# A change to a kernel

A Trainium2 kernel in Tile. Each change is traced through the code before it is run; then its result is given, and at the end why.

## The inputs

From the reference program:

~~~python
D_MODEL = 1024
BATCH = 1
SEQ = 2048
DEPTH = 1
CHUNK = 64
MEM_LEN = 256
FOX_HEADS = 8
FOX_HEAD_DIM = 64
FOX_WIDTH = FOX_HEADS * FOX_HEAD_DIM
POOL_WIDTH = D_MODEL - FOX_WIDTH
POOL_WINDOWS = (2, 4, 8, 16)
POOL_GROUPS = len(POOL_WINDOWS)
POOL_GROUP_DIM = POOL_WIDTH // POOL_GROUPS
IN_COLS = 3 * FOX_WIDTH + POOL_WIDTH + FOX_HEADS
MEM_HEADS = 4
MEM_HEAD_DIM = 128
MEM_WIDTH = MEM_HEADS * MEM_HEAD_DIM
D_FF = ((-(-8 * D_MODEL // 3) + 255) // 256) * 256
Q_BLOCK = 128
EPS = 1e-6
kernel_name = "fox_pool_hybrid_encoder"
_drawn_inputs = setup_inputs
def setup_inputs(seed: int = 0) -> dict:
    key = jax.random.key(seed)
    ks = jax.random.split(key, 24)
    f32 = jnp.float32
    D = D_MODEL
    def nrm(k, shape, fan_in):
        return jax.random.normal(k, shape, f32) * (fan_in ** -0.5)
    def gain(k, shape):
        return 1.0 + 0.05 * jax.random.normal(k, shape, f32)
    return {
        "x": jax.random.normal(ks[0], (BATCH, SEQ, D), f32),
        "mem": jax.random.normal(ks[1], (BATCH, MEM_LEN, D), f32),
        "g_mix": gain(ks[2], (DEPTH, D)),
        "w_in": nrm(ks[3], (DEPTH, D, IN_COLS), D),
        "b_forget": 3.0 + 0.5 * jax.random.normal(ks[4], (DEPTH, FOX_HEADS), f32),
        "g_q_fox": gain(ks[5], (DEPTH, FOX_HEAD_DIM)),
        "g_k_fox": gain(ks[6], (DEPTH, FOX_HEAD_DIM)),
        "w_pool": nrm(ks[7], (DEPTH, POOL_GROUPS, POOL_GROUP_DIM, POOL_GROUP_DIM), POOL_GROUP_DIM),
        "pool_scale": gain(ks[8], (DEPTH, POOL_WIDTH)),
        "w_out": nrm(ks[9], (DEPTH, D, D), D),
        "g_mem_q": gain(ks[10], (DEPTH, D)),
        "g_mem_kv": gain(ks[11], (DEPTH, D)),
        "w_mem_q": nrm(ks[12], (DEPTH, D, MEM_WIDTH), D),
        "w_mem_kv": nrm(ks[13], (DEPTH, D, 2 * MEM_WIDTH), D),
        "g_q_mem": gain(ks[14], (DEPTH, MEM_HEAD_DIM)),
        "g_k_mem": gain(ks[15], (DEPTH, MEM_HEAD_DIM)),
        "w_mem_out": nrm(ks[16], (DEPTH, MEM_WIDTH, D), MEM_WIDTH),
        "g_ffn": gain(ks[17], (DEPTH, D)),
        "w_gate_up": nrm(ks[18], (DEPTH, D, 2 * D_FF), D),
        "w_down": nrm(ks[19], (DEPTH, D_FF, D), D_FF),
    }
def setup_inputs(seed=0):
    import zlib
    import numpy as np
    out = dict(_drawn_inputs(seed))
    spreads = {}
    factors = {'g_q_fox': 6.075,
     'g_k_fox': 5.966,
     'g_mem_q': 8.0,
     'g_mem_kv': 8.0,
     'g_q_mem': 8.0,
     'g_k_mem': 8.0,
     'g_ffn': 8.0}
    for name, (base, spread) in spreads.items():
        noise = np.random.default_rng([zlib.crc32(name.encode()), seed]).standard_normal(out[name].shape)
        drawn = base * np.exp(spread * noise) if base else spread * noise
        out[name] = __import__('jax').numpy.asarray(drawn.astype(out[name].dtype))
    for name, factor in factors.items():
        out[name] = (out[name] * factor).astype(out[name].dtype)
    return out
~~~

## The kernel

This version passes the check below. Parts that the changes do not touch are left out, as marked.

~~~python
from contextlib import ExitStack
import concourse.bass as bass
import concourse.tile as tile
from concourse import mybir
from concourse.masks import make_identity
from concourse._compat import with_exitstack
F32 = mybir.dt.float32
F32R = mybir.dt.float32r
AF = mybir.ActivationFunctionType
ALU = mybir.AluOpType
AX = mybir.AxisListType
PSUM = bass.MemoryType.PSUM
DRAM = bass.MemoryType.DRAM
P = 128
S = 2048
D = 1024
KD = D // P
NT = S // P
# ... lines 19 to 26 left out
FF = 2816
NF = FF // P
EPS = 1e-6
BIG = 3.0e38
# ... lines 31 to 34 left out
def block_kernel(ctx: ExitStack, tc: tile.TileContext, x, xT, memT, cols, rows, w_qkvf, w_p, w_pool, w_out,
                 w_mem_q, w_mem_kv, w_mem_out, w_gu, w_down, g_ffn_row, out):
# ... lines 37 to 39 left out
    act, dve, pool, pe, sp = nc.scalar, nc.vector, nc.gpsimd, nc.tensor, nc.sync
    def opened(stack, name, bufs=1, **kw):
# ... lines 42 to 56 left out
    def rsqrt(outp, ms, inv_n=None):
        if inv_n is not None:
            pool.tensor_scalar(out=ms, in0=ms, scalar1=inv_n, scalar2=EPS, op0=ALU.mult, op1=ALU.add)
# ... lines 60 to 64 left out
    dr = opened(ctx, "dr", space=DRAM)
# ... lines 66 to 82 left out
    def more_constants():
        dve.tensor_copy(identr[:], ident[:])
        dve.tensor_scalar(out=gqf, in0=gqf, scalar1=-(DH ** -0.5), scalar2=None, op0=ALU.mult)
        dve.tensor_scalar(out=gqm[:], in0=gq_mem, scalar1=P ** -0.5, scalar2=None, op0=ALU.mult)
    rstd = cst.tile([P, NT], F32, name="rstd")
    qkT = [[dr.tile([H // 2, P, S], F32, name=f"qkT{n}{c}") for c in "hl"] for n in range(2)]
    vd = dr.tile([H, P, NT, P], F32, name="vd")
    cd = dr.tile([P, P], F32, name="cd")
    ld = [dr.tile([P, 4], F32, name=f"ld{n}") for n in range(4 * H)]
    mkvd = dr.tile([4, P, 1024], F32, name="mkvd")
    catT = [dr.tile([FOXW, 512], F32, name=f"catT{n}") for n in range(4)]
    h1d = [dr.tile([P, D], F32, name=f"h1d{n}") for n in range(NT)]
    h2d = [dr.tile([P, D], F32, name=f"h2d{n}") for n in range(NT)]
    wod = [dr.tile([P, D], F32, name=f"wod{n}") for n in range(NG)]
    wqd = [dr.tile([2, P, MW], F32, name=f"wqd{n}") for n in range(KD)]
    xTk = xT.rearrange("(k p) t -> p k t", p=P)
    B = 256
# ... lines 100 to 108 left out
    class Slots:
        def __init__(self, pl, shape, name, n):
            self.pl, self.shape, self.name = pl, shape, name
            self.free = list(range(n))
        def take(self, dt):
            n = self.free.pop(0)
# ... lines 115 to 117 left out
    def x_load(b, src=xTk, qs=range(4)):
        while len(xlow) > 4:
            xsl.free.append(xlow.pop(0))
        tiles = []
        for q in qs:
            n, raw = xsl.take(F32)
            sp.dma_start(raw[:], src[:, 2 * q:2 * q + 2, b * B:(b + 1) * B])
            tiles.append((n, raw))
        return tiles
    def x_split(tiles, qs=range(4), *after):
        for q in qs:
# ... lines 129 to 133 left out
            xsl.free.append(n)
            xlow.append(m)
            tiles[q] = hi, lo
    def x_part(tiles, k):
        return tuple(t_[:, k % 2] for t_ in tiles[k // 2])
    def x_parts(tiles):
        return tuple(zip(*(x_part(tiles, k) for k in range(KD))))
    def split_gain(hi, lo, raw, gain):
        act.activation(hi, raw, AF.Copy, scale=gain)
        dve.scalar_tensor_tensor(out=lo, in0=raw, scalar=gain, in1=f(hi), op0=ALU.mult, op1=ALU.subtract)
    def split(hi, lo, raw, gain=None, eng=None):
# ... lines 145 to 154 left out
    with ExitStack() as c0:
# ... lines 156 to 162 left out
        def row_stat(i):
            ms = xp.tile([P, 1], F32, tag="ms", name="ms", bufs=2)
            row = xrows.pop(i)[:]
            act.activation(row, row, AF.Square, scale=1.0 / 32.0, accum_out=ms[:])
            rsqrt(rstd[:, i:i + 1], ms[:])
        def mem_square(q, raw):
            sq = zp.tile([P, 4, P], F32, tag="st", name="msq", bufs=4)[:].rearrange("p a c -> p (a c)")
            act.activation(sq, raw.rearrange("p a c -> p (a c)"), AF.Square, scale=1.0 / 32.0)
            msq.append(sq)
# ... lines 172 to 201 left out
        def split_kv(k):
            t_ = slab(k % 3, dt=F32R)
            hi, lo = t_[:, :2 * MW], t_[:, 2 * MW:]
# ... lines 205 to 212 left out
        def split_w_in(k):
# ... lines 214 to 217 left out
            wsl.free.append(n)
# ... lines 219 to 270 left out
        mkv = [t_[:, a] for t_ in mks_ for a in range(2)]
        mkh, mkl = (t_.rearrange("p (h m) -> p h m", h=MH) for t_ in mkv[:2])
        mvh, mvl = (t_.rearrange("p (m c) -> p m c", m=2) for t_ in mkv[2:])
        mks, msk = ([zp.tile([P, MH, P], F32, tag="st", name="mks", bufs=4) for _ in range(2)] for _ in range(2))
        for m in range(2):
            act.activation(mks[m][:].rearrange("p h d -> p (h d)"), kv[m][0][:], AF.Copy, scale=mr[:, m:m + 1])
# ... lines 277 to 280 left out
        def mem_key_norms():
            for m in range(2):
# ... lines 283 to 287 left out
                dve.tensor_tensor(out=mks[m][:], in0=mks[m][:], in1=rk[:].unsqueeze(2).to_broadcast([P, MH, P]),
                                  op=ALU.mult)
# ... lines 290 to 298 left out
        with ExitStack() as c1:
# ... lines 300 to 307 left out
            def scaled(i, zps):
                z = slab(i % 2)
                for n in zps:
                    act.activation(z[:, ZC[n]:ZC[n + 1]], zps[n][:], AF.Copy, scale=rstd[:, i:i + 1])
# ... lines 312 to 321 left out
            def normed_heads(i, z):
# ... lines 323 to 331 left out
                act.activation(qn, z[:, :1024], AF.Square, scale=0.125)
# ... lines 333 to 337 left out
            def gained_heads(z, qn, rq):
                qf = qn.rearrange("p (h d) -> p h d", d=DH)
                qa = qn.rearrange("p (a h d) -> p a h d", a=2, h=H)
                dve.tensor_tensor(out=qf, in0=z[:, :1024].rearrange("p (h d) -> p h d", d=DH),
                                  in1=rq[:].unsqueeze(2).to_broadcast([P, 2 * H, DH]), op=ALU.mult)
                rows_ = slab(2)[:, :1024]
                done = dve.tensor_tensor(out=rows_.rearrange("p (a h d) -> p a h d", a=2, h=H), in0=qa,
                                         in1=gqs[:].unsqueeze(2).to_broadcast([P, 2, H, DH]), op=ALU.mult)
# ... lines 346 to 348 left out
            def to_heads(i, zr, qs):
                rows_, done = zr
                for q in qs:
# ... lines 352 to 357 left out
                    for to, t_ in zip(qkT[q], (hi, lo)):
                        sp.dma_start(to[:, :, i * P:(i + 1) * P].rearrange("e p t -> p e t"), f(t_[:]))
# ... lines 360 to 371 left out
            def load_w_p(k):
                if k < NPRE:
                    raw = zp.tile([P, 4, P], F32, tag="st", name="wpr", bufs=4)
                else:
                    if k == NPRE:
                        wprs.append(xp.tile([P, KD - NPRE, 4, P], F32, tag="xrow", name="wpr", bufs=1))
# ... lines 378 to 382 left out
            def stat_diag(b):
                diag = xp.tile([P, 2, P], F32, tag="xsq", name="diag", bufs=2)[:]
                for j in range(2):
                    dve.tensor_scalar(out=diag[:, j], in0=ident[:], scalar1=rstd[:, 2 * b + j:2 * b + j + 1],
                                      scalar2=None, op0=ALU.mult)
# ... lines 388 to 396 left out
            def columns(b, zs, rb, prev):
                pT = pt.tile([P, NG, HIS + B], F32, tag="pT", name="pT", bufs=2)
                if prev is None:
                    pool.memset(pT[:, :, :HIS], 0.0)
                else:
                    dve.tensor_copy(pT[:, :, :HIS], prev[:, :, B:B + HIS])
                per = NG // len(zs)
                for i, z in enumerate(zs):
                    dve.tensor_tensor(out=pT[:, per * i:per * i + per, HIS:], in0=z[:, :per],
                                      in1=rb.unsqueeze(1).to_broadcast([P, per, B]), op=ALU.mult)
                return pT
            def cumulated():
# ... lines 409 to 415 left out
                dve.scalar_tensor_tensor(out=e[:], in0=mn[:], scalar=2.0, in1=flv, op0=ALU.mult, op1=ALU.subtract)
                act.activation(e[:], e[:], AF.Exp)
                act.activation(e[:], e[:], AF.Ln, bias=ones[:, 0:1], scale=1.0)
# ... lines 419 to 438 left out
            def split_w_mem_q(n, raw):
                hi = zp.tile([P, 4, P], F32, tag="st", name="wqh", bufs=4)[:].rearrange("p a c -> p (a c)")
                split(hi.bitcast(F32R), raw.bitcast(F32R), raw, g_mem_q[:, n:n + 1])
                for a, t_ in enumerate((hi, raw)):
                    sp.dma_start(wqd[n][a], t_)
            NPRE = 6
# ... lines 445 to 447 left out
            for b in range(NB):
                hs, ls = x_parts(xt)
                for j in range(2):
# ... lines 451 to 463 left out
                    else:
# ... lines 465 to 471 left out
                        zps.update(project(i, j, hs, ls, range(1, 4)))
# ... lines 473 to 494 left out
            zs = [zpp.tile([P, 2, B], F32, tag="z", name="zp", bufs=4) for _ in range(NG)]
# ... lines 496 to 512 left out
            for g in range(NG):
                wop_raw.append(pt.tile([P, D], F32, tag="xr", name="wr", bufs=4))
# ... lines 515 to 520 left out
    def load_values(h):
        v = hp.tile([P, NT, P], F32R, tag="v", name="v", bufs=2)
# ... lines 523 to 536 left out
    with xstack:
# ... lines 538 to 557 left out
        def windows(b, pT):
            cur = pT
            mixed = pt.tile([P, NG, B], F32, tag="mixed", name="mixed")
            for st in range(NG):
# ... lines 562 to 564 left out
                dve.tensor_tensor(out=nx[:, st:, lead:], in0=cur[:, st:, lead:],
                                   in1=cur[:, st:, lead - sh:HIS + B - sh], op=ALU.add)
                dve.scalar_tensor_tensor(out=mixed[:, st], in0=nx[:, st, HIS:], scalar=1.0 / (2 * sh),
                                         in1=pT[:, st, HIS:], op0=ALU.mult, op1=ALU.subtract)
                if b == 0:
                    dve.tensor_tensor(out=mixed[:, st, :HIS], in0=nx[:, st, HIS:2 * HIS], in1=pinv[:, st],
                                      op=ALU.mult)
                    dve.tensor_tensor(out=mixed[:, st, :HIS], in0=mixed[:, st, :HIS], in1=pT[:, st, HIS:2 * HIS],
                                      op=ALU.subtract)
                cur = nx
# ... lines 575 to 582 left out
        def out_pool(b, mxh, mxl):
            for j in range(2):
                i = 2 * b + j
                ts = slice(j * P, (j + 1) * P)
                if b < NB - 1:
                    xr = pt.tile([P, D], F32, tag="xr", name="xr", bufs=4)[:]
                    sp.dma_start(xr, x[i * P:(i + 1) * P, :])
                else:
                    xr = x_last[:, j]
                for a in range(2):
# ... lines 593 to 597 left out
                    summed[:] = [dve.tensor_tensor(out=xr[:, as_], in0=ps[:], in1=xr[:, as_], op=ALU.add)]
                (pool if b < NB - 1 else sp).dma_start(h1d[i][:], xr)
        with in_order():
            mixed, mxs, wop = {}, {}, {}
            for n in range(NB + 2):
                if 0 < n < NB:
                    hs, ls = nxt
                    zs = [zpp.tile([P, 2, B], F32, tag="z", name="zp", bufs=4) for _ in range(2)]
# ... lines 606 to 624 left out
                if n == NB:
                    lstack.close()
                    hp = opened(hps, "hp")
                    x_last = hp.tile([P, 2, D], F32, tag="v", name="xr", bufs=2)
# ... lines 629 to 632 left out
                if n - 2 >= 0:
                    out_pool(n - 2, *mxs.pop(n - 2))
                if 0 <= n - 1 < NB:
                    mxs[n - 1] = mixed_parts(mixed.pop(n - 1))
# ... lines 637 to 653 left out
    def load_cat(i):
        c = (wdp.tile([P, NT, P], F32R, tag="wd", name="v", bufs=1) if i == 1 else
             hp.tile([P, NT, P], F32R, tag="v", name="v", bufs=2))
# ... lines 657 to 659 left out
        hi, lo, raw = cats[i][:3]
        dve.tensor_copy(hi, raw)
        sub_hi(lo, raw, hi)
    with ExitStack() as c0:
# ... lines 664 to 670 left out
        def later(n, fn):
            due.append([n, fn])
# ... lines 673 to 678 left out
        def row_tile(b, g, dt):
            n, w_ = f"s{b}g{g}", min(1024, 512 * (b + 1) - 1024 * g)
            t_ = spool.tile([P, 4 * w_ + 2], dt, tag=n, name=n, bufs=1)
            if dt == F32R:
                dve.memset(f(t_[:, 4 * w_:]), 0.0)
            return t_[:, :4 * w_].rearrange("p (q c) -> p q c", q=4)
        masks = {}
        def masked_row(n):
# ... lines 687 to 690 left out
            masks[n] = cm = hp.tile([P, 512], F32, tag="cm", name="cm", bufs=3)
            pool.affine_select(out=cm[:, :w_], in_=heads[h][3][:, 512 * b:512 * b + w_], pattern=[[-1, w_]],
                               compare_op=ALU.is_ge, fill=BIG, base=q * P, channel_multiplier=1)
        def score_items(unit):
            h, b = unit["u"]
            qs, kh, kl, cb, v = unit["head"]
# ... lines 697 to 700 left out
            for q in range(4):
                i = 4 * b + q
                n = (i + 1) * P
                s = [t_[:, q] for t_ in tiles]
                row = 16 * h + 4 * b + q
                cm = masks.pop(row)
                mx = tpool.tile([P, 5], F32, tag="mx", name="mx", bufs=8)
                for c in range(b + 1):
# ... lines 709 to 711 left out
                    for a, kk in enumerate((kh, kl)):
                        pe.matmul(ps[:, :w], lhsT=qs[:, i * P:(i + 1) * P], rhs=kk[:, cs],
                                  start=(a == 0), stop=(a == 1))
                    dve.tensor_tensor_reduce(out=s[c // 2][:, 512 * (c % 2):512 * (c % 2) + w], in0=ps[:, :w], in1=(cm[:, :w] if c == b else cb[:, cs]),
                                             scale=1.0, scalar=BIG, op0=ALU.add, op1=ALU.min, accum_out=mx[:, c:c + 1])
                    if c == b:
# ... lines 718 to 722 left out
                        def expo(s=s, l=l, q=q, ng=ng, n=n, g=0):
                            v_ = s[g][:, :min(1024, n - 1024 * g)]
                            unit["exps"][g].append(act.activation(v_, v_, AF.Exp, bias=ng, scale=-1.0,
# ... lines 726 to 745 left out
        def finish(unit, acc):
# ... lines 747 to 753 left out
            later(SCALE, lambda: scale(unit, fo))
        def scale(unit, fo):
            h, b = unit["u"]
            rows = P if h < H - 1 else DH
            pool.tensor_tensor(out=fo[:rows].rearrange("p (q t) -> p q t", q=4), in0=fo[:rows].rearrange("p (q t) -> p q t", q=4),
                               in1=unit["lb"][:rows].rearrange("p (t q) -> p q t", q=4), op=ALU.mult)
# ... lines 760 to 764 left out
        def value_items(unit):
            h, b = unit["u"]
            v = unit["head"][4]
# ... lines 768 to 770 left out
            state = dict(n=0)
# ... lines 772 to 777 left out
            def step(flush=False):
                for e_ in list(wait):
# ... lines 780 to 783 left out
            for j in range(nk):
# ... lines 785 to 790 left out
                for q in range(q0, 4):
                    t_ = turned(tp[:, q * P:(q + 1) * P], rows[:, q, j % 8 * P:(j % 8 + 1) * P])
                    if j % 8 == 0:
                        needs(t_, exps[q])
# ... lines 795 to 799 left out
                if nchunk[0] % SHARE == 0 and 0 < j < nk - 4 and not (h == H - 1 and b >= 2):
# ... lines 801 to 803 left out
                    pool.tensor_tensor(out=ph[:], in0=pf[:], in1=ones[:, 0:1].to_broadcast([P, 512]), op=ALU.mult)
# ... lines 805 to 808 left out
                wait.append([lag, (j, q0, ph, pl)])
# ... lines 810 to 816 left out
        units = [dict(u=(h, b)) for h in range(H) for b in range(NT // 4)]
        def halves(pl):
            t_ = [slab(n, pl, F32R) for n in range(4)]
            return [(t_[n // 4][:, n % 4 * 512:(n % 4 + 1) * 512], t_[2 + n // 4][:, n % 4 * 512:(n % 4 + 1) * 512])
                        for n in range(8)]
        def load_w_of():
            for n, (hi, lo) in enumerate(halves(hpa)):
# ... lines 824 to 827 left out
        def load_w_q():
            for n, (hi, lo) in enumerate(halves(hpb)):
# ... lines 830 to 833 left out
                if n == KD - 1:
                    last_parts.append(lambda hi=hi, lo=lo, n=n: split(hi, lo, f(lo), g_mem_q[:, n:n + 1]))
        def all_scores():
            for un in units:
# ... lines 838 to 844 left out
                un["head"] = heads[h]
# ... lines 846 to 870 left out
    def viewed(pl, tag, w, eng):
        v_ = pl.tile([P, w + 16], F32R, tag=tag, name=tag, bufs=1)
        eng.memset(f(v_[:, w:]), 0.0)
        return v_[:, :w]
    def turn(bank, src, n, hi, lo, gain=None, after=None):
        for q in range(0, n, 4):
            tp = bank()
            for e_ in range(4):
                if after is None:
                    pe.transpose(tp[:, e_], src[:, q + e_], ident[:])
                else:
                    needs(turned(tp[:, e_], src[:, q + e_]), after)
            if gain is None:
                act.copy(hi(q), tp[:])
                sub_hi(lo(q), tp[:], hi(q))
            else:
                act.activation(hi(q), tp[:], AF.Copy, scale=gain)
                dve.scalar_tensor_tensor(out=lo(q), in0=tp[:], scalar=gain, in1=f(hi(q)), op0=ALU.mult,
                                         op1=ALU.subtract)
    FT = 512
    hTd = [dr.tile([KD, P, FT], F32, name=f"hTd{n}") for n in range(S // FT)]
# ... lines 892 to 898 stand in the diff
    ops = {}
    def slab_op(op):
        n = SLABS.index(op)
        hi, lo = (slab(2 * (n % 2) + c, (hpa, hpb)[n // 2], F32R) for c in range(2))
        ops[op] = [(hi[:, j * FT:(j + 1) * FT], lo[:, j * FT:(j + 1) * FT]) for j in range(4)]
    def token_ops(ps_, j, raw, names, eng=dve):
        x11, x12, x21, x22 = raw
        for n, x_ in enumerate(raw):
            sp.dma_start(x_, hTd[2 * ps_ + n // 2][j + 4 * (n % 2)])
        tt = lambda o, p_, q_, op, e_=dve: e_.tensor_tensor(out=o, in0=p_, in1=q_, op=op)
        def put(nm, v):
            if nm in names:
                split(*ops[nm][j], v)
            elif nm in late_d:
                pool.dma_start(late_d[nm][j][:], v)
        put("x11", x11)
        put("x12", x12)
        put("x22", x22)
        tt(x22, x21, x22, ALU.add)
        tt(x21, x11, x21, ALU.subtract, eng)
        yield
        tt(x11, x22, x11, ALU.subtract)
        put("s2", x11)
        put("s1", x22)
        put("s3", x21)
        tt(x12, x12, x11, ALU.subtract, eng)
        put("s4", x12)
        yield
    LATE = 4
    def turn_normed(i, q, hn, tp, st, after=None):
        for e_ in range(4):
            src = hn[:, e_ * P:(e_ + 1) * P]
            if after is None:
                pe.transpose(tp[:, e_], src, ident[:])
            else:
                needs(turned(tp[:, e_], src), after)
        dve.tensor_tensor(out=st[:], in0=tp[:], in1=gffn[:, q:q + 4].unsqueeze(2).to_broadcast([P, 4, P]), op=ALU.mult)
        pool.dma_start(hTd[i // 4][q:q + 4, :, i % 4 * P:(i % 4 + 1) * P].rearrange("k p t -> p k t"), st[:])
    def raw_in_v(j):
        v = hp.tile([P, 4, FT], F32, tag="v", name="xraw", bufs=2)
        return [v[:, n] for n in range(4)]
    places = []
    def word_pair():
        if not places:
            places.extend(range(8))
        t_ = pair_place(places.pop(0))
        return t_[:, 0], t_[:, 1]
    def weights_raw(t, pl, tag):
        raw = pl.tile([P, KD, 2, P], F32, tag=tag, name="graw", bufs=2 if tag == "v" else 1)
        sp.dma_start(raw[:], w_gu[t].rearrange("p (k a c) -> p k a c", k=KD, a=2))
        return raw
    def weight_steps(raw, w, tie=(), pair=None):
        b = {(kh, a): raw[:, 4 * kh:4 * kh + 4, a] for kh in range(2) for a in range(2)}
        quad = lambda v: v.rearrange("p (k c) -> p k c", k=4)
        sum_ = lambda n: quad(hp.tile([P, FT], F32, tag="cm", name=n, bufs=3)[:])
        def put(nm, v):
            w[nm] = hi, lo = word_pair()
            needs(act.copy(quad(hi), v), *(tie if nm == "t2" else ()))
            sub_hi(quad(lo), v, quad(hi))
        def put_half(v, *names):
            parts = word_pair()
            n = len(names) * B
            hi, lo = (t_[:, :n].rearrange("p (k c) -> p k c", c=P) for t_ in parts)
            act.copy(hi, v)
            sub_hi(lo, v, hi)
            for m, nm in enumerate(names):
                w[nm] = tuple(t_[:, m * B:(m + 1) * B] for t_ in parts)
        sub = lambda o, p_, q_: dve.tensor_tensor(out=o, in0=p_, in1=q_, op=ALU.subtract)
        put("b11", b[0, 0])
        yield
        t1 = sum_("t1")
        sub(t1, b[0, 1], b[0, 0])
        t2 = sum_("t2")
        sub(t2, b[1, 1], t1)
        if pair is None:
            t4 = b[1, 0]
            sub(t4, b[1, 0], t2)
        else:
            t4 = b[0, 0]
            sub(t4, b[1, 0], t2)
            odd = b[1, 0]
            put_half(pair, "h11", "h21")
            both = sum_("ht")
            sub(both[:, :2], odd[:, :2], pair[:, :2])
            sub(both[:, 2:], odd[:, 2:], both[:, :2])
            put_half(both, "ht1", "ht2")
            sub(odd[:, :2], odd[:, 2:], odd[:, :2])
            put_half(odd, "ht3", "h22")
            sub(pair[:, 2:], pair[:, 2:], both[:, 2:])
            put_half(pair[:, 2:], "ht4")
        put("t2", t2)
        yield
        put("t1", t1)
        yield
        sub(b[0, 1], b[1, 1], b[0, 1])
        put("t3", b[0, 1])
        put("t4", t4)
        put("b22", b[1, 1])
        yield
    def weight_ops(raw, tie=(), pair=None):
        w = {}
        for _ in weight_steps(raw, w, tie, pair):
            pass
        return w
    wwp = opened(hps, "wwp")
# ... lines 1004 to 1007 left out
    with ExitStack() as c0:
# ... lines 1009 to 1036 left out
        def query(h1, first=False, row=None):
# ... lines 1038 to 1055 left out
            act.activation(junk, h1[:], AF.Square, scale=1.0 / 32.0, accum_out=ms[:])
# ... lines 1057 to 1061 left out
        def query_norm(r, hTh, hTl):
# ... lines 1063 to 1067 left out
            act.activation(mqt[:, :MW], ps[:], AF.Copy, scale=r[:])
            sq = hp.tile([P, MH, P], F32, tag="cm", name="mqsq", bufs=3)
# ... lines 1070 to 1074 left out
            done = pool.tensor_tensor(out=mq, in0=mq, in1=r4[:].unsqueeze(2).to_broadcast([P, MH, P]), op=ALU.mult)
# ... lines 1076 to 1081 left out
        def softmax(i, mqh, mql, late):
# ... lines 1083 to 1090 left out
            for h in range(MH):
                act.activation(pm[:, h], sc[:, h], AF.Exp, bias=ng[:, h:h + 1], scale=1.0, accum_out=l4[:, h:h + 1])
            dve.reciprocal(l4[:], l4[:])
            eng = dve if late else pool
            done = eng.tensor_tensor(out=pm, in0=pm, in1=l4[:].unsqueeze(2).to_broadcast([P, MH, MEM]), op=ALU.mult)
# ... lines 1096 to 1102 left out
        def mem_values(pTh, pTl):
            moh, mol = (pair_place(n)[:].rearrange("p a (h t) -> p (a h) t", t=B) for n in (5, 6))
            for h2 in range(2):
                mo = bigp.tile([P, 2, B], F32, tag="mo", name="mops", bufs=2)
                for e_ in range(2):
                    h = 2 * h2 + e_
# ... lines 1109 to 1111 left out
                act.copy(moh[:, 2 * h2:2 * h2 + 2], mo[:])
                sub_hi(mol[:, 2 * h2:2 * h2 + 2], mo[:], moh[:, 2 * h2:2 * h2 + 2])
            return moh, mol
        def mem_out(i, h1, mo, a):
# ... lines 1116 to 1122 left out
            if a == 1:
                pool.dma_start(h2d[i][:], h1[:])
# ... lines 1125 to 1130 left out
                act.activation(hn, h1[:], AF.Square, scale=1.0 / 32.0, accum_out=ms[:])
                r = tk.tile([P, 1], F32, tag="fr", name="fr", bufs=2)
                rsqrt(r[:], ms[:])
                done = act.activation(hn, h1[:], AF.Copy, scale=r[:])
                hns[i] = (hn, None) if last else (viewed(ptp, f"pm{i % 2}", D, pool), done)
        hns = {}
        def ffn_turn(i):
            hn, after = hns.pop(i)
            own = h1p.tile([P, KD, P], F32, tag="h1", name="hst", bufs=6) if i == NT - 5 else None
            for q in range(0, KD, 4):
                turn_normed(i, q, hn[:, q * P:(q + 4) * P], bigp.tile([P, 4, P], F32, tag="tp", name="tp2", bufs=2),
                            own[:, q:q + 4] if own is not None else hp.tile([P, 4, P], F32, tag="cm", name="hst", bufs=3),
# ... lines 1143 to 1147 left out
        tokens = lambda n: [next(todo, None) for _ in range(n)]
        with in_order(EN.SP):
# ... lines 1150 to 1160 left out
            mkh, mkl = (t_.rearrange("p (h m) -> p h m", h=MH) for t_ in mkv[:2])
            mvh, mvl = (t_.rearrange("p (m c) -> p m c", m=2) for t_ in mkv[2:])
            wm = {}
            for n in range(NT + 1):
                if n < NT:
                    mqd[n] = query_norm(*qd.pop(n))
                if n - 5 in hns and n < NT:
                    ffn_turn(n - 5)
                ahead = n < 4
                i = n + 2 if ahead else n + 1
                if i < NT and i not in h1s:
                    load_tile(i)
                    if not ahead:
# ... lines 1174 to 1178 left out
                elif n < 4:
                    for h in range(2 * n - 4, 2 * n - 2):
                        for a in range(2):
                            wm[h, a] = hi, lo = [w4.tile([P, 512], F32R, name=f"wm{h}{a}{c}") for c in "hl"]
                            raw = hp.tile([P, 512], F32, tag="cm", name="wmr", bufs=3)
# ... lines 1184 to 1186 left out
                if i % 2 == 1 and 0 <= i < NT:
                    mod[i // 2] = mem_values(*pts.pop(i // 2))
# ... lines 1189 to 1191 left out
                if n == NT:
                    head_raw = weights_raw(0, wdp, "wd")
# ... lines 1194 to 1196 left out
                if 0 <= i < NT:
                    pmd[i] = softmax(i, *qtd.pop(i), i >= NT - 3)
                i = n - 2
                if 0 <= i < NT:
                    if i % 2 == 0:
                        pts[i // 2] = [ptp.tile([P, MH, 2, B], F32R, tag=t, name=t, bufs=1) for t in ("pTh", "pTl")]
                    weights_tm(*pmd.pop(i), *pts[i // 2], i % 2)
# ... lines 1204 to 1206 left out
                if ahead:
# ... lines 1208 to 1212 left out
                if ahead:
                    out_fox(n + 2, 1)
                elif i < NT:
                    mem_out(i, h1s.pop(i), mod[i // 2], 1)
                if n < NT:
                    qtd[n] = query_t(*mqd.pop(n))
                if n >= NT - 1:
                    tokens(1)
            out_mem = lambda i, a: mem_out(i, h1s[i], mod[i // 2], a)
            out_mem(NT - 3, 0)
            tokens(1)
            weights_tm(*pmd.pop(NT - 1), *pts[NT // 2 - 1], 1)
            out_mem(NT - 3, 1)
            mod[NT // 2 - 1] = mem_values(*pts.pop(NT // 2 - 1))
            ffn_turn(NT - 5)
            tokens(1)
            places.extend((0, 1, 2, 3, 4, 5, 6, 7))
            head = {}
            head_steps = weight_steps(head_raw, head)
            for i in range(NT - 2, NT):
                for a in range(2):
                    out_mem(i, a)
                    next(head_steps)
    with hps, ExitStack() as c0:
# ... lines 1237 to 1251 stand in the diff
        def put_late(op):
            for j in range(4):
                hi, lo = ops[op][j]
                needs(act.copy(hi, late_raw[op][j]), *(emptied[:1] if op == "x22" else ()))
                sub_hi(lo, late_raw[op][j], hi)
        quarters = {}
        def quarter_ops(raws, *after):
            wide = [(wdp.tile([P, 4, FT], F32R, tag="wd", name="x12q", bufs=1) if n == 0 else
                     fb.tile([P, 4, FT], F32R, tag=f"x12q{n}", name=f"x12q{n}", bufs=1))[:] for n in range(3)]
            first_ = fb.tile([P, 4, B], F32R, tag="x12f", name="x12f", bufs=1)[:]
            tt = lambda o, p_, q_, op: dve.tensor_tensor(out=o, in0=p_, in1=q_, op=op)
            def put(t_, j, v):
                needs(act.copy(t_[:, j], v), *after)
                sub_hi(t_[:, 2 + j], v, t_[:, j])
            for j in range(2):
                r0, r1 = raws[j], raws[j + 2]
                put(first_, j, r0[:, :B])
                put(wide[0], j, r1)
                tt(r1[:, B:], r0[:, B:], r1[:, B:], ALU.add)
                tt(r0[:, B:], r0[:, :B], r0[:, B:], ALU.subtract)
                tt(r0[:, :B], r1[:, B:], r0[:, :B], ALU.subtract)
                tt(r1[:, :B], r1[:, :B], r0[:, :B], ALU.subtract)
                put(wide[1], j, r1)
                put(wide[2], j, r0)
            part = lambda t_, c: [(t_[:, j, c:c + B], t_[:, 2 + j, c:c + B]) for j in range(2)]
# ... lines 1277 to 1317 stand in the diff
            for j in range(4):
                cs = slice(j * P, (j + 1) * P)
                mm3(ps, (wop[0][:, cs], wop[1][:, cs]), ops_now[xop][j], first and j == 0, j == 3, not first)
        def quarter(ps, wop, xop, first):
            for j in range(2):
                cs = slice(j * P, (j + 1) * P)
                mm3(ps, (wop[0][:, cs], wop[1][:, cs]), quarters[xop][j], first and j == 0, j == 1, not first)
        def gate_up(ps_, between, follow, head, turned=0):
# ... lines 1326 to 1350 stand in the diff
                    next(follow)
                if odd:
                    u, c0, c1 = bank(7)[:, :B], bank(3 * ((t + 1 + turned) % 2) + 2), c[:, B:]
                    s0 = prev["s1"]
                    quarter(u, w["h11"], "a11", True)
                    quarter(c1, w["ht1"], "s1", True)
                    quarter(c0[:, :B], w["h21"], "a12", True)
                    add(s0[:, :B], u)
                    add(s1[:, B:], c1)
# ... lines 1360 to 1368 stand in the diff
                        act_sums(ps_, k, blocks, ("s1", "s2"))
                if odd:
                    quarter(u, w["ht2"], "s2", False)
                    quarter(c1, w["h22"], "s4", False)
                    add(s1[:, :B], u)
                    add(s1[:, :B], c1)
                elif not cur:
                    next(follow)
                if prev:
                    product(prev["b"], prev["w"]["b22"], "s4", False)
                    add(prev["s2"], prev["b"])
                if odd:
                    quarter(u, w["ht3"], "s3", False)
                    quarter(c0[:, B:], w["ht4"], "a22", True)
                    add(s0[:, B:], u)
                    add(s1[:, B:], u)
                    add(s0, c0)
                    for s_ in (s0, s1):
                        act.activation(s_, s_, AF.Silu)
                if prev:
                    dve.tensor_tensor(out=prev["s2"], in0=prev["s2"], in1=prev["s1"], op=ALU.mult)
                    blocks["a12" if last else "a11"] = prev["s2"]
                    pool.dma_start(actd[prev["t"]][2 * ps_][:], prev["s2"])
                    act_sums(ps_, k, blocks, ("s4",) if last else ("s3",))
                if cur:
# ... lines 1394 to 1406 stand in the diff
        def down(ps_, between):
# ... lines 1408 to 1414 stand in the diff
                        (as_("s3"), ws("t3"), X, False, "22"), (as_("s4"), wd(1, 1), Y, False, "12"),
                        (ad(1, 1), ws("t4"), X, False, "21"))
            outs = {}
            step, raw = 0, None
            for n, (xs, wsrc, banks, begins, to) in enumerate(products):
                ps = [bank(m) for m in banks] if begins else held[banks]
                if begins:
                    held = {**(held if n else {}), banks: ps}
                last = n == len(products) - 1
                place = lambda j: (slice((4 * (2 * ps_ + int(to[0]) - 1) + j) * P, (4 * (2 * ps_ + int(to[0]) - 1) + j + 1) * P),
                                   slice((int(to[1]) - 1) * FT, int(to[1]) * FT))
                def part(j, k, x, w):
# ... lines 1427 to 1433 stand in the diff
                def take(j, fresh):
                    o = outs[to][j]
                    dve.tensor_tensor(out=o, in0=ps[j], in1=o, op=ALU.add)
                    if not fresh or to == "21":
                        rows_, cs = place(j)
                        pool.dma_start(out[rows_, cs], o)
                def halves_out(j):
                    o = outs[to][j]
                    rows_, cs = place(j)
                    more = bank(Y[0])[:, :FT // 2]
                    for c, to_ in ((0, ps[j][:, :FT // 2]), (FT // 2, more)):
                        part_ = slice(c, c + FT // 2)
                        for k, (x, w) in kept.items():
                            mm3(to_, (x[0][:, j * P:(j + 1) * P], x[1][:, j * P:(j + 1) * P]),
                                (w[0][:, part_], w[1][:, part_]), c > 0 and k == NK - TAIL, k == NK - 1, c == 0)
                        if c == 0:
                            dve.tensor_tensor(out=o, in0=ps[j], in1=o, op=ALU.add)
                        else:
                            dve.tensor_tensor(out=o[:, part_], in0=more, in1=o[:, part_], op=ALU.add)
                        sp.dma_start(out[rows_, cs.start + c:cs.start + c + FT // 2], o[:, part_])
                fresh = to not in outs
                kept = {}
                for k in range(NK):
                    for job in between.get(step, ()):
                        job()
                    if step % 2 == 0:
                        raw = hp.tile([P, 4, FT], F32, tag="v", name="draw", bufs=2)
# ... lines 1461 to 1466 left out
                    if fresh and k == NK - 3:
                        outs[to] = [residual(j) for j in range(4)]
                    if last and k >= NK - TAIL:
# ... lines 1470 to 1474 left out
                    if not last or k < NK - 1:
                        yield
                for j in range(4):
                    if ps_ == 1 and last and j == 3:
                        halves_out(j)
                        break
                    for k, (x, w) in kept.items():
                        part(j, k, x, w)
                    take(j, fresh)
            yield
        TAIL = 3
        with in_order(EN.SP):
            for op in ("x12", "x22"):
                load_late(op)
            late_ops()
            turns = {}
            def last_op():
                load_late("s4")
                put_late("s4")
            early = {(0, 2): [lambda: quarter_ops(late_raw["x12"], *emptied[:1])], (0, 3): [lambda: put_late("x22")],
                     (1, 1): [last_op]}
# ... lines 1496 to 1505 stand in the diff
                        slab_op(op)
                    late_ops()
                raw = wdp.tile([P, 4, FT], F32, tag="wd", name="xraw", bufs=1)
# ... lines 1509 to 1515 stand in the diff
            for ps_ in range(2):
# ... lines 1517 to 1523 stand in the diff
                    pass
def _laid_out(inp):
    import numpy as np
    a = {k: np.asarray(v) for k, v in inp.items()}
    col = lambda v, n: v.reshape(n, P).T
    pinv = np.zeros((NG, 16), np.float32)
    for g in range(NG):
        w = 2 << g
        pinv[g] = np.float32(1.0) / np.minimum(np.arange(16) + 1, w).astype(np.float32)
    w_in = a["w_in"][0]
    gu = a["w_gate_up"][0].reshape(KD, P, 2, NF, P)
    wd = a["w_down"][0]
    cols = [col(a["g_mix"][0], 8), col(a["g_mem_q"][0], 8), col(a["g_mem_kv"][0], 8),
            col(a["pool_scale"][0], 4), col(a["g_q_mem"][0], 1), col(a["g_k_mem"][0], 1), np.zeros((P, 2), np.float32)]
    rows = [a["g_q_fox"][0], a["g_k_fox"][0], a["b_forget"][0], pinv.reshape(-1)]
    arr = {
        "x": a["x"][0], "xT": a["x"][0].T, "memT": a["mem"][0].T,
        "cols": np.concatenate(cols, axis=1), "rows": np.concatenate(rows),
        "w_qkvf": np.concatenate([w_in[:, :3 * FOXW], w_in[:, 3 * FOXW + POOLW:]], axis=1),
        "w_p": w_in[:, 3 * FOXW:3 * FOXW + POOLW],
        "w_pool": a["w_pool"][0], "w_out": a["w_out"][0], "w_mem_q": a["w_mem_q"][0],
        "w_mem_kv": a["w_mem_kv"][0], "w_mem_out": a["w_mem_out"][0],
        "w_gu": gu.transpose(3, 1, 0, 2, 4).reshape(NF, P, KD * 2 * P),
        "w_down": wd.reshape(FF, 2, 512).transpose(1, 0, 2),
# ... lines 1548 to 1550 left out
def kernel(**inputs):
# ... lines 1552 to 1555 left out
    for name, a in _laid_out(inputs).items():
        arrays[f"in_{name}_dram"] = a
        args.append(nc.dram_tensor(f"in_{name}_dram", a.shape, mybir.dt.from_np(a.dtype), kind="ExternalInput").ap())
    args.append(nc.dram_tensor("out_0_dram", (S, D), F32, kind="ExternalOutput").ap())
# ... lines 1560 to 1563 left out
~~~

## The check

Each version is built for the chip and then run in the instruction-level simulator with its race detector on. The run must end, and the outputs must be finite and agree with the reference within bounds. A version can fail by a data race, a semaphore race, a deadlock, NaN or inf, wrong values, a read of memory that it has not written, or a refusal by the build. The simulator fills memory that was never written with NaN and refuses most reads of bytes that still belong to an earlier tile. Tile gives a tile its slot at its first write; tiles of one tag take their slots in the order in which the code first writes them, while other ready work may be reordered; a deadlock over slots is found when the kernel is built.

## Change 1, to the kernel above

~~~diff
--- before.py
+++ after.py
@@ -892,7 +892,8 @@
     actd = [[dr.tile([P, FT], F32, name=f"act{t}b{n}") for n in range(S // FT)] for t in range(NF)]
     SLABS = ("x11", "s3", "s2", "s1")
     NK = NF // 2
-    wsum = [{f"t{n}": dr.tile([P, FT], F32, name=f"wt{n}k{k}") for n in range(1, 5)} for k in range(NK)]
+    wsum = [dr.tile([P, 4, FT], F32, name=f"wt{k}") for k in range(NK)]
+    WSUM = ("t1", "t3", "t4", "t2")
     act_sum = [[{f"s{n}": dr.tile([P, FT], F32, name=f"as{n}k{k}p{p_}") for n in range(1, 5)} for k in range(NK)]
                for p_ in range(2)]
     late_d = {"s4": [dr.tile([P, FT], F32, name=f"s4d{j}") for j in range(4)]}
@@ -1237,15 +1238,26 @@
         fb = opened(c0, "ffb")
         fps = opened(c0, "fps", space=PSUM)
         last_pair.append(fb)
-        temp = lambda n: fb.tile([P, FT], F32, tag="t", name=n, bufs=12)[:]
+        SETS = dict(s1=[0, 1], s2=[2, 3, 4], s3=[5, 6], sum=[7, 8], h2=[9], o=list(range(8)))
+        def temp(name, kind):
+            SETS[kind].append(SETS[kind].pop(0))
+            n = SETS[kind][-1]
+            return fb.tile([P, FT], F32, tag=f"t{n}", name=name, bufs=1)[:]
+        def wide_temp(name):
+            return fb.tile([P, 2 * FT], F32, tag="tw", name=name, bufs=1)[:]
         bank = lambda n: fps.tile([P, FT], F32, tag=f"bk{n}", name=f"bk{n}", bufs=1)[:]
         OPS = ("x11", "s2", "s1", "s3", "s4", "x22")
         def late_ops():
             for op in ("s4", "x22"):
                 ops[op] = [tuple(fb.tile([P, FT], F32R, tag=f"{op}{c}{j}", name=f"{op}{c}{j}", bufs=1)[:]
                                  for c in "hl") for j in range(4)]
+        def raws_of(op):
+            if op == "x22":
+                return [temp("xr", "o") for _ in range(4)]
+            t_ = wide_temp("xr")
+            return [t_[:, :FT], t_[:, FT:], temp("xr", "sum"), temp("xr", "sum")]
         def load_late(op):
-            late_raw[op] = [temp("xr") for _ in range(4)]
+            late_raw[op] = raws_of(op)
             for j in range(4):
                 sp.dma_start(late_raw[op][j], late_d[op][j][:] if op == "s4" else hTd[int(op == "x22")][j + 4])
         emptied, copied = [], []
@@ -1277,41 +1289,51 @@
             quarters.update(a11=part(first_, 0), a12=part(wide[0], 0), a22=part(wide[0], B), s4=part(wide[1], 0),
                             s1=part(wide[1], B), s2=part(wide[2], 0), s3=part(wide[2], B))
         late_raw = {}
+        def late_half(i, a):
+            hv = temp("h2", "h2")
+            sp.dma_start(hv, h2d[i][:, a * FT:(a + 1) * FT])
+            return hv
         def late_tile(i):
-            halves = [temp("h2") for _ in range(2)]
             ms = fb.tile([P, 2], F32, tag="fms", name="fms", bufs=2)
-            for a, hv in enumerate(halves):
-                sp.dma_start(hv, h2d[i][:, a * FT:(a + 1) * FT])
+            for a in range(2):
+                hv = late_half(i, a)
                 act.activation(bank(6), hv, AF.Square, scale=1.0 / 32.0, accum_out=ms[:, a:a + 1])
             pool.tensor_tensor(out=ms[:, 0:1], in0=ms[:, 0:1], in1=ms[:, 1:2], op=ALU.add)
             r = fb.tile([P, 1], F32, tag="fr", name="fr", bufs=2)
             rsqrt(r[:], ms[:, 0:1])
-            for hv in halves:
-                act.activation(hv, hv, AF.Copy, scale=r[:])
+            scaled_ = lambda v: act.activation(v, v, AF.Copy, scale=r[:])
+            half = [hv]
+            scaled_(hv)
             def turn_(a):
-                turn_normed(i, 4 * a, halves[a], bank(6).rearrange("p (k t) -> p k t", k=4),
-                            fb.tile([P, 4, P], F32, tag="t", name="hst", bufs=12))
+                turn_normed(i, 4 * a, half.pop(), bank(6).rearrange("p (k t) -> p k t", k=4),
+                            hp.tile([P, 4, P], F32, tag="cm", name="hst", bufs=3))
+                if a:
+                    half.append(late_half(i, 0))
+                    scaled_(half[0])
             return turn_
-        def down_sums(k):
-            b11, b12, b21, b22 = down_raw.pop(k)
+        down_raw = {}
+        def load_down(n):
+            k, c = divmod(n, 2)
+            down_raw[n] = raw = wide_temp("wdr").rearrange("p (n c) -> p n c", n=4)
+            for m in range(2):
+                sp.dma_start(raw[:, 2 * m:2 * m + 2], w_down[:, (2 * k + m) * P:(2 * k + m + 1) * P,
+                                                             c * B:(c + 1) * B].rearrange("a p c -> p a c"))
+        def down_sums(n):
+            k, c = divmod(n, 2)
+            raw = down_raw.pop(n)
+            b11, b12, b21, b22 = (raw[:, m] for m in range(4))
             sub = lambda o, p_, q_: dve.tensor_tensor(out=o, in0=p_, in1=q_, op=ALU.subtract)
             sub(b11, b12, b11)
             sub(b12, b22, b12)
             sub(b22, b22, b11)
             sub(b21, b21, b22)
-            for nm, v in (("t1", b11), ("t3", b12), ("t2", b22), ("t4", b21)):
-                pool.dma_start(wsum[k][nm][:], v)
-        down_raw = {}
-        def load_down(k):
-            down_raw[k] = [temp("wdr") for _ in range(4)]
-            for n, t_ in enumerate(down_raw[k]):
-                sp.dma_start(t_, w_down[n % 2, (2 * k + n // 2) * P:(2 * k + n // 2 + 1) * P, :])
+            pool.dma_start(wsum[k][:, :, c * B:(c + 1) * B], raw)
         def act_sums(ps_, k, blocks, names):
             to = lambda nm: act_sum[ps_][k][nm]
             for nm in names:
                 p_, q_, op = dict(s3=("a11", "a21", ALU.subtract), s1=("a21", "a22", ALU.add),
                                   s2=("s1", "a11", ALU.subtract), s4=("a12", "s2", ALU.subtract))[nm]
-                blocks[nm] = temp(nm)
+                blocks[nm] = temp(nm, "sum")
                 pool.tensor_tensor(out=blocks[nm], in0=blocks[p_], in1=blocks[q_], op=op)
                 pool.dma_start(to(nm)[:], blocks[nm])
         def product(ps, wop, xop, first):
@@ -1326,25 +1348,26 @@
             prev = None
             blocks = {}
             add = lambda o, ps: dve.tensor_tensor(out=o, in0=ps, in1=o, op=ALU.add)
+            def load_weights(t):
+                raw, pair = weights_raw(t, hp, "v"), None
+                if t % 2:
+                    pair = fb.tile([P, 4, P], F32, tag="pair", name="pair", bufs=1)[:]
+                    sp.dma_start(pair, w_gu[t - 1].rearrange("p (k a c) -> p k a c", k=KD, a=2)[:, 4:, 0])
+                return raw, pair
+            ahead = None if head else load_weights(0)
             for t in range(NF + 1):
                 cur = None
                 odd = t % 2 == 1 and t < NF
                 jobs = lambda n: [job() for job in between.get((t, n), ())]
                 if t < NF:
                     jobs(0)
-                    if t == 0 and head:
-                        w = head
-                    else:
-                        raw, pair = weights_raw(t, hp, "v"), None
-                        if odd:
-                            pair = fb.tile([P, 4, P], F32, tag="pair", name="pair", bufs=1)[:]
-                            sp.dma_start(pair, w_gu[t - 1].rearrange("p (k a c) -> p k a c", k=KD, a=2)[:, 4:, 0])
-                        w = weight_ops(raw, copied[4:5] if t == 5 else (), pair)
+                    now, ahead = ahead, load_weights(t + 1) if t + 1 < NF else None
+                    w = weight_ops(now[0], copied[4:5] if t == 5 else (), now[1]) if now else head
                     jobs(1)
                     a, b, c = (bank(3 * ((t + turned) % 2) + n) for n in range(3))
                     cur = dict(t=t, w=w, a=a, b=b)
                     product(a, w["b11"], "x11", True)
-                    s1 = cur["s1"] = temp("s1")
+                    s1 = cur["s1"] = temp("s1", "s1")
                     emptied.append(act.copy(s1, a))
                     jobs(2)
                 else:
@@ -1360,9 +1383,8 @@
                 if prev:
                     k, last = divmod(prev["t"], 2)
                     product(prev["a"], prev["w"]["t4"], "x22", False)
-                    g1 = temp("g1")
-                    act.activation(g1, prev["a"], AF.Silu)
-                    dve.tensor_tensor(out=prev["s3"], in0=prev["s3"], in1=g1, op=ALU.mult)
+                    act.activation(prev["a"], prev["a"], AF.Silu)
+                    dve.tensor_tensor(out=prev["s3"], in0=prev["a"], in1=prev["s3"], op=ALU.mult)
                     blocks["a22" if last else "a21"] = prev["s3"]
                     pool.dma_start(actd[prev["t"]][2 * ps_ + 1][:], prev["s3"])
                     if last:
@@ -1394,13 +1416,13 @@
                     if not prev:
                         product(b, w["t1"], "s1", True)
                     product(a, w["t2"], "s2", False)
-                    cur["s2"] = temp("s2")
+                    cur["s2"] = temp("s2", "s2")
                     copied.append(act.copy(cur["s2"], a))
                     jobs(3)
                     if prev:
                         product(b, w["t1"], "s1", True)
                     product(a, w["t3"], "s3", False)
-                    cur["s3"] = temp("s3")
+                    cur["s3"] = temp("s3", "s3")
                     act.copy(cur["s3"], a)
                     dve.tensor_tensor(out=cur["s3"], in0=b, in1=cur["s3"], op=ALU.add)
                 prev = cur
@@ -1408,7 +1430,7 @@
             X, Y = ((0, 1, 2, 6), (3, 4, 5, 7))[::1 if ps_ == 0 else -1]
             wd = lambda a, odd: lambda k: w_down[a, (2 * k + odd) * P:(2 * k + odd + 1) * P, :]
             ad = lambda half, odd: lambda k: actd[2 * k + odd][2 * ps_ + half][:]
-            ws = lambda nm: lambda k: wsum[k][nm][:]
+            ws = lambda nm: lambda k: wsum[k][:, WSUM.index(nm)]
             as_ = lambda nm: lambda k: act_sum[ps_][k][nm][:]
             products = ((ad(0, 0), wd(0, 0), X, True, "11"), (ad(0, 1), wd(0, 1), Y, True, "11"),
                         (as_("s2"), ws("t2"), X, False, "12"), (as_("s1"), ws("t1"), Y, True, "22"),
@@ -1427,7 +1449,7 @@
                     mm3(ps[j], (x[0][:, j * P:(j + 1) * P], x[1][:, j * P:(j + 1) * P]), w,
                         begins and k == 0, k == NK - 1, not begins)
                 def residual(j):
-                    o = temp("o")
+                    o = temp("o", "o")
                     rows_, cs = place(j)
                     sp.dma_start(o, h2d[rows_.start // P][:, cs])
                     return o
@@ -1496,10 +1518,10 @@
             for n in range(LATE):
                 early[4 + 2 * n, 1] = [lambda n=n: turns.update({n: late_tile(NT - LATE + n)})]
                 for a in range(2):
-                    early.setdefault((5 + 2 * n + a, 1 - a), []).append(lambda n=n, a=a: turns[n](a))
-            for k in range(NK - 1):
-                early.setdefault((2 * k + 2, 3), []).append(lambda k=k: load_down(k))
-                early.setdefault((2 * k + 3, 1), []).append(lambda k=k: down_sums(k))
+                    early.setdefault((6 + 2 * n - a, a), []).append(lambda n=n, a=a: turns[n](a))
+            for n in range(2 * NK - 2):
+                early.setdefault((n + 1, 3), []).append(lambda n=n: load_down(n))
+                early.setdefault((n + 2, 1), []).append(lambda n=n: down_sums(n))
             def next_ops(j):
                 if j == 0:
                     for op in SLABS:
@@ -1509,7 +1531,7 @@
                 for _ in token_ops(1, j, [raw[:, n] for n in range(4)], OPS):
                     pass
             def next_quarters():
-                raws = [temp("xr") for _ in range(4)]
+                raws = raws_of("x12")
                 for j in range(4):
                     sp.dma_start(raws[j], hTd[2][j + 4])
                 quarter_ops(raws)
@@ -1517,7 +1539,9 @@
                 ops_now = dict(ops)
                 between = {20 + 14 * j: [lambda j=j: next_ops(j)] for j in range(4)}
                 between[68] = [next_quarters]
-                between.update({2: [lambda: load_down(NK - 1)], 5: [lambda: down_sums(NK - 1)]})
+                for n in range(2):
+                    between.update({2 + 4 * n: [lambda n=n: load_down(2 * NK - 2 + n)],
+                                    5 + 4 * n: [lambda n=n: down_sums(2 * NK - 2 + n)]})
                 after = down(ps_, {} if ps_ else between)
                 gate_up(ps_, early if ps_ == 0 else {}, after, head if ps_ == 0 else None, ps_)
                 for _ in after:
~~~

### Trace

1. The hunks in order.
 - `wsum` becomes one DRAM tile `[P, 4, FT]` per k; `WSUM` names its four planes.
 - `temp` loses its single tag `t` with `bufs=12` and gets ten tags `t0`..`t9`, `bufs=1` each, drawn by rotation from `SETS`. `wide_temp` adds tag `tw` (`[P, 2*FT]`, one slot).
 - `raws_of` puts the raw `x22` in four `"o"` temps, and any other late operand in `tw` plus two `"sum"` temps. `load_late` uses it.
 - `late_tile` works with one half in `t9`, reloading half 0 after turning half 1; `hst` moves to `hp` tag `cm`.
 - `load_down`/`down_sums` go by half columns through `tw`, with one store into `wsum[k]`.
 - `act_sums` uses `"sum"`. `gate_up` prefetches weights by one trip, draws s1, s2 and s3 from their sets, and applies Silu in place in bank `prev["a"]`.
 - `ws` indexes the planes; `residual` uses `"o"`; the `early` and `between` schedules and `next_quarters` change.

2. DRAM layout of the weight sums. `down_sums` writes b11, b12, b21, b22 as raw[:, 0..3]: b11 holds t1, b12 holds t3, b21 holds t4 and b22 holds t2. `WSUM = ("t1", "t3", "t4", "t2")` gives the same planes. The load puts `raw[:, 2*m:2*m+2]` from `w_down[a, (2k+m) rows]`, so index 2m+a, matching the old `n % 2` and `n // 2`. The planes agree. Halves c=0,1 cover columns 0:256 and 256:512.

3. Rotation of s1, s2 and s3 in the steady state. s1 at t takes `t0` for even t and `t1` for odd t; its last use is `prev["s2"] * prev["s1"]` in trip t+1, before trip t+2 reuses it. s2 of trip 2k is a11, last read by `act_sums(..., ("s1","s2"))` in trip 2k+2; three tags 2, 3, 4 mean its reuse comes in trip 2k+3. s3 of trip 2k (a21, tag 5) is last read in trip 2k+2 by `s1 = a21 + a22`, and that trip writes its own s3 (tag 5) only at its end. These counts suffice.

4. Rotation of `"sum"`: per k the order is s3, s1, s2, s4 on two tags. From a start at 7: s3 in 7, s1 in 8, s2 in 7 (reads 8), s4 in 8 (reads s2 in 7). s1 is finished with once s2 is computed and its store is done. Two tags are enough there.

5. Silu in place: `act.activation(prev["a"], prev["a"], AF.Silu)` is a ScalarE fp32 read and write of PSUM, which is legal. The following `tensor_tensor` has one PSUM input, `prev["a"]`, and one SBUF input, within the limit of one PSUM tensor input that the Trainium skill states on its page "PSUM — Partial Sum Buffer". Nothing further here.

6. First trips of the `"o"` set. Do the tags of the late raw `x22` clash with the s sets? The block opens with `for op in ("x12", "x22"): load_late(op)`.
 - `x12` takes `tw`, then `"sum"`: tags 7 and 8.
 - `x22` takes four `"o"` temps. `SETS["o"]` is `list(range(8))`; each call moves the first entry to the end and uses it, so the tags are 0, 1, 2, 3. The `sp.dma_start` loads are the first writes, so the raws hold `t0`..`t3`.

7. Who frees those four slots? The raw `x22` is read only by `put_late("x22")`, registered as `(0, 3): [lambda: put_late("x22")]`. `jobs(3)` of trip 0 stands after `cur["s2"] = temp("s2", "s2")` and its `act.copy`. With `bufs=1`, tag `t0` is not free until `act.copy(hi, late_raw["x22"][0])` and its `sub_hi` have run.

8. What trip 0 writes before that. `s1 = cur["s1"] = temp("s1", "s1")` takes the first entry of `[0, 1]`: tag `t0`. Its first write is `emptied.append(act.copy(s1, a))`, before `jobs(2)`. This copy must wait for slot `t0`, held by raw `x22[0]`. Likewise `cur["s2"]` takes `t2`, held by raw `x22[2]`, and its copy is also written before `jobs(3)`.

9. Could the scheduler pull `put_late`'s reads ahead of the blocked s1 copy? Other ready work may be reordered, so program order alone does not settle it. The deciding line is in `put_late`: `needs(act.copy(hi, late_raw[op][j]), *(emptied[:1] if op == "x22" else ()))`. At the time `jobs(3)` runs, `emptied[0]` is the trip 0 `act.copy(s1, a)`. The body of `needs` is left out; its use with an instruction and predecessors makes the first argument follow the others. So the copy of raw `x22[0]` follows the s1 copy.

10. The cycle is then: s1 copy waits for the release of tag `t0`; that release waits for the copy out of raw `x22[0]`; that copy waits on the s1 copy. No alternative slot exists, since `t0` has one. Before the change twelve slots of tag `t` took x12 (4), x22 (4) and then s1, which fitted. Can an earlier `"o"` draw shift the rotation? The printed calls before this are none: `residual` runs only inside `down`, later than trip 0. `quarter_ops` at `(0, 2)` frees `t7`, `t8` and `tw`, not `t0`.

11. Remaining places, briefly. `quarter_ops` also uses `emptied[:1]`, but its raws hold `tw`, `t7` and `t8`, which trip 0's s1 does not want, so it adds no cycle of its own. `last_op` at `(1, 1)` reuses `tw` and 7, 8 after those are freed, ahead of `load_down(0)` at `(1, 3)`. In `late_tile`, half 0 is released by its Square before half 1 takes `t9`; turning half 1 at `(5 + 2n, 1)` pops it before half 0 is reloaded. The next tile's `(4 + 2n, 1)` jobs come with the turn of half 0 at `(6 + 2n, 0)`, which runs first as `jobs(0)`.

12. Weighing. The layouts and the steady rotations hold. The start does not: `t0` is claimed by the raw `x22` and by trip 0's s1, while the reader that frees it is tied behind s1's copy. It needs no particular timing, and it concerns slots, so it should surface when the kernel is built. The forecast is a deadlock.

Verdict before the run: it deadlocks (chance of passing: 5 in 100).

### Result

The version deadlocked.

~~~text
DeadlockException: Deadlock detected!
Tile s1_15102 (needed by I-15103, InstTensorCopy from kernel.py::1371) is waiting for a slot of tag 't0' of pool 'ffb' (bufs=1); all of that tag's slots are held by xr_15059.
Tile ww4_15211 (needed by I-15212, InstTensorCopy from kernel.py::957) is waiting for a slot of tag 'ww4' (without tag= or offset=, a tile's tag is its name) of pool 'wwp' (bufs=1); all of that tag's slots are held by ww4_15032.
Tile ww7_15221 (needed by I-15222, InstTensorCopy from kernel.py::957) is waiting for a slot of tag 'ww7' (without tag= or offset=, a tile's tag is its name) of pool 'ffb' (bufs=1); all of that tag's slots are held by ww7_15191.
Tile ww3_15208 (needed by I-15209, InstTensorCopy from kernel.py::957) is waiting for a slot of tag 'ww3' (without tag= or offset=, a tile's tag is its name) of pool 'wwp' (bufs=1); all of that tag's slots are held by ww3_15029.
Tile xr_15224 (needed by I-15227, InstDMACopy from kernel.py::1262) is waiting for a slot of tag 'tw' of pool 'ffb' (bufs=1); all of that tag's slots are held by xr_15052.
Tile ww6_15218 (needed by I-15219, InstTensorCopy from kernel.py::957) is waiting for a slot of tag 'ww6' (without tag= or offset=, a tile's tag is its name) of pool 'wwp' (bufs=1); all of that tag's slots are held by ww6_15183.
Tile ww5_15215 (needed by I-15216, InstTensorCopy from kernel.py::957) is waiting for a slot of tag 'ww5' (without tag= or offset=, a tile's tag is its name) of pool 'wwp' (bufs=1); all of that tag's slots are held by ww5_15035.
Tile ww1_15201 (needed by I-15202, InstTensorCopy from kernel.py::963) is waiting for a slot of tag 'ww1' (without tag= or offset=, a tile's tag is its name) of pool 'wwp' (bufs=1); all of that tag's slots are held by ww1_14993.
Tile ww0_15390 (needed by I-15391, InstTensorCopy from kernel.py::957) is waiting for a slot of tag 'ww0' (without tag= or offset=, a tile's tag is its name) of pool 'wwp' (bufs=1); all of that tag's slots are held by ww0_15197.
[cut]
~~~

## Trying a fix

Steps 8 to 10 found it: s1_15102 is trip 0's s1, and xr_15059, holding the single slot of t0, is raw x22[0]. The raws must avoid t0 and t2, both written before put_late("x22"). Reordering "o" supplies that. The message is cut.

~~~diff
--- before.py
+++ after.py
@@ -1239,5 +1239,5 @@
         fps = opened(c0, "fps", space=PSUM)
         last_pair.append(fb)
-        SETS = dict(s1=[0, 1], s2=[2, 3, 4], s3=[5, 6], sum=[7, 8], h2=[9], o=list(range(8)))
+        SETS = dict(s1=[0, 1], s2=[2, 3, 4], s3=[5, 6], sum=[7, 8], h2=[9], o=[1, 3, 4, 6, 0, 2, 5, 7])
         def temp(name, kind):
             SETS[kind].append(SETS[kind].pop(0))
~~~

The raws take t1, t3, t4 and t6, while trip 0 writes t0 and t2 before put_late and t5 after it. No space is added. Residuals alternate {0, 2, 5, 7} and {1, 3, 4, 6}; t7 stays outside the last product's group, so next_quarters at step 68 finds it finished. A slot or race fault in the prefetch or late tiles could still lie hidden behind the first, but the printed orders recount well. Chance of passing: 80 in 100.

The patched version passed the check.

The run confirms that the reordered `"o"` list builds and passes; the patched version was not run on a chip. It takes the cycle on `t0` away, keeps all of the change and adds no explicit dependency; it only changes which tiles wait for which slots. "The raws must avoid t0 and t2" claims too much: `emptied[:1]` names the s1 copy, so `t2` has no such tie, and no run tested it alone. The printed code shows no other place to mend.

## Why change 1 failed

The rule that decides the case comes from the code: with `bufs=1`, a tag's next tile is first written once the readers of its last one are done, so none of those readers may be tied behind that write. The body of `needs` is not printed.

Before the change the tie stood too, but the twelve slots of tag `t` held the 4 + 4 raws and s1 together.

On a chip. The build stops while the instructions are being ordered, so no program exists and nothing reaches a chip.

The trace in hindsight. The forecast was right. Steps 6 to 10 decided it, and they hold. Step 9 rested on the unprinted body of `needs`; the message agrees with its reading. Step 11's view that `quarter_ops` adds no root cycle fits the message too: `tw` is wanted there by a later load. Step 8's second overlap, s2 of trip 0 on `t2`, is not named in the printed part of the message. It lacks the tie that closes the cycle on `t0`, and the patched version does not have it. Steps 2 to 5 concern lines that the patched version keeps, and it passed the check.

To carry over. When a shared multi-slot tag is split into single-slot tags, list which tile holds each tag, at start-up as well as in the steady state, and check that no reader which frees a tag has to follow the first write of that tag's next tile, directly or through other instructions.
